# A change to a kernel

A Trainium2 kernel in raw Bass. Each change is traced through the code before it is run; then its result is given, and at the end why.

## The inputs

From the reference program:

~~~python
D_MODEL = 1024
BATCH = 1
SEQ = 512
DEPTH = 2
HEAD_DIM = 64
GM_GROUPS = 4
GM_CHUNK = 128
GM_WIDTH = GM_GROUPS * HEAD_DIM
DA_HEADS = 4
DA_QK_DIM = HEAD_DIM // 2
DA_V_DIM = HEAD_DIM
DA_QK_WIDTH = DA_HEADS * 2 * DA_QK_DIM
DA_WIDTH = DA_HEADS * DA_V_DIM
NSA_HEADS = 8
NSA_KV_GROUPS = 2
NSA_WIDTH = NSA_HEADS * HEAD_DIM
NSA_KV_WIDTH = NSA_KV_GROUPS * HEAD_DIM
CMP_LEN = 32
CMP_STRIDE = 16
CMP_HIDDEN = 256
SLC_LEN = 64
SLC_TOPK = 16
WIN = 512
FORCE_BONUS = 1000.0
Q_BLOCK = 128
SLC_Q_BLOCK = 64
D_FF = 2816
ROPE_THETA = 10000.0
EPS = 1e-6
N_MOD = 9
D_MIX = GM_WIDTH + DA_WIDTH + NSA_WIDTH
IN_WIDTHS = (GM_WIDTH, GM_WIDTH,
             DA_QK_WIDTH, DA_QK_WIDTH, DA_WIDTH,
             NSA_WIDTH, NSA_KV_WIDTH, NSA_KV_WIDTH, NSA_KV_WIDTH,
             NSA_KV_WIDTH, NSA_KV_WIDTH, NSA_KV_WIDTH, 3 * NSA_HEADS)
D_IN = 2 * GM_WIDTH + 2 * DA_QK_WIDTH + DA_WIDTH + NSA_WIDTH + 6 * NSA_KV_WIDTH + 3 * NSA_HEADS
DEPTH_2 = 1
D_MIX_2 = D_MODEL
def setup_inputs(seed=0):
    out = dict(first_inputs(seed))
    for name, value in second_inputs(seed + 1).items():
        if name != "x":
            out[name + "_2"] = value
    return out
def setup_inputs(seed=0):
    import zlib
    import numpy as np
    out = dict(_drawn_inputs(seed))
    spreads = {}
    factors = {'gm_ln_g': 5.217, 'da_lambda': 8.0, 'da_sub_g': 4.984, 'nsa_cmp_pe': 28.253}
    for name, (base, spread) in spreads.items():
        noise = np.random.default_rng([zlib.crc32(name.encode()), seed]).standard_normal(out[name].shape)
        drawn = base * np.exp(spread * noise) if base else spread * noise
        out[name] = __import__('jax').numpy.asarray(drawn.astype(out[name].dtype))
    for name, factor in factors.items():
        out[name] = (out[name] * factor).astype(out[name].dtype)
    return out
~~~

## The kernel

This version passes the check below. Parts that the changes do not touch are left out, as marked.

~~~python
import math
from contextlib import ExitStack
import numpy as np
import concourse.bass as bass
from concourse import mybir
F32 = mybir.dt.float32
U32 = mybir.dt.uint32
F32R = mybir.dt.float32r
BF16 = mybir.dt.bfloat16
ALU = mybir.AluOpType
ACT = mybir.ActivationFunctionType
X = mybir.AxisListType.X
P = 128
D = 1024
S = 512
L = 2
KD = D // P
TT = S // P
FF = 2816
KF = FF // P
HD = 64
NC = (S - 32) // 16 + 1
# ... lines 23 to 35 left out
P_BADA, P_NG, P_LNG, P_BS, P_SUBG, P_LAMV, P_PE, P_ALL = 0, 72, 96, 352, 608, 609, 737, 769
# ... lines 37 to 39 left out
class Chain:
# ... lines 41 to 48 left out
    def wait(self):
        self.eng.wait_ge(self.sem, self.base + self.n)
        if self.passed is not None:
            self.eng.sem_inc(self.passed, 1)
# ... lines 53 to 55 left out
    def leave(self, turns):
        assert self.n == self.per, (self.n, self.per)
        self.base, self.n = 0, self.outer + turns * self.per
def semaphores(nc, ctx, names):
    sems = {}
    for n in names.split():
        n, _, many = n.partition("*")
        own = [ctx.enter_context(nc.semaphore(f"{n}{k}" if many else n)) for k in range(int(many or 1))]
        sems[n] = own if many else own[0]
    return sems
def clear(nc, sems):
    with nc.Block() as block:
        @block.sync
        def _(sp):
            for own in sems.values():
# ... lines 71 to 94 stand in the diff
        with nc.Block() as block:
# ... lines 96 to 117 stand in the diff
                for k in range(KD):
# ... lines 119 to 129 stand in the diff
                    pool.wait_ge(M["w_hi"], n + 1)
                    nc.gpsimd.tensor_tensor(T.wlo[:, n], T.wraw[:, n % 2], T.whi[:, n].bitcast(F32),
                                            ALU.subtract).then_inc(M["w_lo"], 1)
            @block.tensor
            def _(pe):
                pe.wait_ge(M["lc_const"], 16)
                for k in range(KD):
                    pe.wait_ge(M["n_sq"], k + 1)
                    nc.tensor.matmul(psN[:, :], T.const[:, C_ONES:C_ONES + P], sq[:, k % 2], start=k == 0,
                                     stop=k == KD - 1).then_inc(M["n_sum"], 1)
            @block.vector
            def _(dve):
                link = Chain(dve, M["m_ch"])
                link.add(nc.vector.memset(T.eps[:, 0:1], EPS))
# ... lines 144 to 158 stand in the diff
Q_SEMS = "n_sq n_acc n_sum n_root n_rstd "
class Stream:
    def __init__(self, nc, T, M, first):
        self.nc, self.T, self.M, self.first = nc, T, M, first
    def ahead(self, sp=None, act=None, pool=None, pe=None):
        if sp is not None:
            for j in range(2):
                sp.sem_inc(self.M["w_in"][j], 32)
        if act is not None:
            act.sem_inc(self.M["w_hi"], 3)
        if pool is not None:
            pool.sem_inc(self.M["w_lo"], 5)
        if pe is not None:
            pe.sem_inc(self.M["w_mm"], 4)
    def load(self, sp, i, j):
        sp.wait_ge(self.M["w_lo"], i * 4 + j + 1)
        sp.dma_start(self.T.wraw[:, j % 2], self.T.d["wts"][self.first + i * 4 + j]).then_inc(self.M["w_in"][j % 2], 16)
    def landed(self, sp, n):
        sp.wait_ge(self.M["w_in"][n % 2], 16 * (n // 2) + 16)
    def round(self, act, i, j):
        act.wait_ge(self.M["w_in"][j % 2], i * 32 + 16 * (j // 2) + 16)
        act.wait_ge(self.M["w_mm"], i * 4 + j + 1)
        self.nc.scalar.activation(self.T.whi[:, j % 4], self.T.wraw[:, j % 2], ACT.Copy).then_inc(self.M["w_hi"], 1)
    def rest(self, pool, i, j):
        pool.wait_ge(self.M["w_hi"], i * 4 + j + 1)
        self.nc.gpsimd.tensor_tensor(self.T.wlo[:, j % 4], self.T.wraw[:, j % 2], self.T.whi[:, j % 4].bitcast(F32),
                                     ALU.subtract).then_inc(self.M["w_lo"], 1)
    def products(self, j, c, out, xh, xl, first, last):
        w = slice(c * P, (c + 1) * P)
        hi, lo = self.T.whi[:, j % 4, w], self.T.wlo[:, j % 4, w]
# ... lines 189 to 202 stand in the diff
            pe.wait_ge(x_split, k + 1)
            for j in range(2):
                mm = self.products(j, k, out[:, j], xh[:, k], xl[:, k], k == 0, k == KD - 1)
                if k == KD - 1:
                    mm.then_inc(self.M["w_mm"], 1)
class Sums:
    def __init__(self, nc, T, M, acc, sq, ps):
        self.nc, self.T, self.M, self.acc, self.sq, self.ps = nc, T, M, acc, sq, ps
    def square(self, act, o, done):
        act.wait_ge(done, o + 1)
        if o >= 3:
            act.wait_ge(self.M["n_acc"], o - 2)
        out = self.acc if o == 0 else self.sq[:, o % 2]
        self.nc.scalar.activation(out, self.T.xT[:, o], ACT.Square).then_inc(self.M["n_sq"], 1)
    def add(self, pool, o):
        pool.wait_ge(self.M["n_sq"], o + 1)
# ... lines 219 to 221 left out
    def total(self, pe):
        ones = self.T.const[:, C_ONES:C_ONES + P]
        pe.wait_ge(self.M["n_acc"], KD - 2)
        self.nc.tensor.matmul(self.ps, ones, self.acc, start=True, stop=False)
        pe.wait_ge(self.M["n_sq"], KD)
        self.nc.tensor.matmul(self.ps, ones, self.sq[:, (KD - 1) % 2], start=False, stop=True).then_inc(self.M["n_sum"], 1)
    def root(self, act):
        act.wait_ge(self.M["n_sum"], 1)
        self.nc.scalar.activation(self.T.rstd[:, :], self.ps, ACT.Sqrt, bias=self.T.eps[:, 0:1]).then_inc(self.M["n_root"], 1)
    def rstd(self, dve):
        dve.wait_ge(self.M["n_root"], 1)
        self.nc.vector.reciprocal(self.T.rstd[:, :], self.T.rstd[:, :]).then_inc(self.M["n_rstd"], 1)
class Weights:
    def __init__(self, nc, ctx, M, tag, kt, w_of):
        self.nc, self.M, self.kt, self.w_of = nc, M, kt, w_of
        self.raw = ctx.enter_context(nc.sbuf_tensor("wraw" + tag, [P, 4, kt * P], F32))
        self.hi = ctx.enter_context(nc.sbuf_tensor("whi" + tag, [P, 2, kt * P], F32R))
        self.lo = ctx.enter_context(nc.sbuf_tensor("wlo" + tag, [P, 2, kt * P], F32R))
    def load(self, sp, i, j):
        sp.wait_ge(self.M["w_lo"], i * 4 + j + 1)
        sp.dma_start(self.raw[:, j], self.w_of(i, j)).then_inc(self.M["w_in"][j], 16)
    def round(self, act, i, j):
        act.wait_ge(self.M["w_in"][j], i * 16 + 16)
        act.wait_ge(self.M["w_mm"], i * 4 + j + 1)
        self.nc.scalar.activation(self.hi[:, j % 2], self.raw[:, j], ACT.Copy).then_inc(self.M["w_hi"], 1)
    def rest(self, pool, i, j):
        pool.wait_ge(self.M["w_hi"], i * 4 + j + 1)
        self.nc.gpsimd.tensor_tensor(self.lo[:, j % 2], self.raw[:, j], self.hi[:, j % 2].bitcast(F32),
                                     ALU.subtract).then_inc(self.M["w_lo"], 1)
    def first(self, step, eng):
        step(eng, 0, 0)
        step(eng, 0, 1)
    def others(self, step, eng, turns):
        if turns > 1:
            with eng.Fori(0, turns - 1) as i:
# ... lines 257 to 262 left out
    def times(self, pe, i, j, out, xh, xl, k0=0, first=True, last=True, x_split=None):
        pe.wait_ge(self.M["w_lo"], i * 4 + j + 5)
        hi, lo = self.hi[:, j % 2], self.lo[:, j % 2]
        for k in range(self.kt):
            w = slice(k * P, (k + 1) * P)
            if x_split is not None and j == 0:
                pe.wait_ge(x_split, k0 + k + 1)
            self.nc.tensor.matmul(out, hi[:, w], xh[:, k0 + k], start=first and k == 0, stop=False)
            self.nc.tensor.matmul(out, hi[:, w], xl[:, k0 + k], start=False, stop=False)
            mm = self.nc.tensor.matmul(out, lo[:, w], xh[:, k0 + k], start=False, stop=last and k == self.kt - 1)
        mm.then_inc(self.M["w_mm"], 1)
N_SEMS = "n_u n_hi n_lo "
def norm_split(nc, T, M, u, hi, lo, gain, shift, act=None, dve=None):
    slots = u.shape[1]
    for k in range(KD + 1):
        if act is not None and k < KD:
            act.wait_ge(M["n_u"], k + 1)
            nc.scalar.activation(hi[:, k], u[:, k % slots], ACT.Identity, bias=shift[:, k:k + 1]).then_inc(M["n_hi"], 1)
        if dve is not None:
            if k < KD:
                if slots == 2 and k >= 2:
                    dve.wait_ge(M["n_lo"], k - 1)
                nc.vector.scalar_tensor_tensor(u[:, k % slots], T.xT[:, k], gain[:, k:k + 1], T.rstd[:, :],
                                               ALU.mult, ALU.mult).then_inc(M["n_u"], 1)
            if k:
                dve.wait_ge(M["n_hi"], k)
                nc.vector.scalar_tensor_tensor(lo[:, k - 1], u[:, (k - 1) % slots], shift[:, k - 1:k],
                                               hi[:, k - 1].bitcast(F32), ALU.add,
                                               ALU.subtract).then_inc(M["n_lo"], 1)
def split(nc, M, x, hi, lo, act=None, dve=None, W=None):
    for k in range(KD):
        if act is not None:
            if k == 3:
                W.first(W.round, act)
            nc.scalar.activation(hi[:, k], x[:, k], ACT.Copy).then_inc(M["x_hi"], 1)
        if dve is not None:
            dve.wait_ge(M["x_hi"], k + 1)
            nc.vector.tensor_tensor(lo[:, k], x[:, k], hi[:, k].bitcast(F32), ALU.subtract).then_inc(M["x_lo"], 1)
FFN_T, PROJ_T, OUT_T = 2 * KF + 3 * KD, NZ, KD
LAYER_T = 2 * FFN_T + PROJ_T + OUT_T
def ffn(nc, T, layer, which):
    m = 2 * which
    shift, gain = T.mod[:, 24 * m:24 * m + 8], T.gain[:, 8 * m:8 * m + 8]
# ... lines 306 to 323 stand in the diff
        wrow = sb("m_wrow", [P, 3, 2, D])
        prod = sb("m_prod", [P, D])
        ps = ctx.enter_context(nc.psum_tensor("f_ps" + str(which), [P, 4, S], F32))
        psD = ctx.enter_context(nc.psum_tensor("f_psD" + str(which), [P, 2, S], F32))
        psN = ctx.enter_context(nc.psum_tensor("f_psN" + str(which), [P, S], F32))
        W = Stream(nc, T, M, layer * LAYER_T + (FFN_T + PROJ_T + OUT_T if which else 0))
        Q = Sums(nc, T, M, a32[:, 0], sg, psN[:, :])
        norm = (nc, T, M, sg, hh, hl, gain, shift)
        with nc.Block() as block:
# ... lines 333 to 339 stand in the diff
                    sp.dma_start(T.par[:, :], T.d["par"][1 - layer]).then_inc(M["f_par"], 16)
                for n in range(UP, UP + 3):
                    W.load(sp, n // 4, n % 4)
                rows = 0
                for o in range(KD):
                    while rows < dots // 2 and 2 * rows < sum(split[:o + 1]):
# ... lines 346 to 352 stand in the diff
                    for n in range(UP + 3 + 3 * o, min(UP + 6 + 3 * o, FFN_T + 4)):
                        W.load(sp, n // 4, n % 4)
                W.load(sp, (FFN_T + 3) // 4, 3)
                for n in (2, 3):
                    W.landed(sp, FFN_T + n)
            @block.gpsimd
            def _(pool):
                W.ahead(pool=pool)
                with pool.Fori(0, KF // 2) as i:
                    W.rest(pool, i, 3)
                    for j in range(3):
                        W.rest(pool, i + 1, j)
                for o in range(KD):
                    for n in range(UP + 3 + 3 * o, UP + 6 + 3 * o):
                        W.rest(pool, n // 4, n % 4)
# ... lines 368 to 370 left out
            def _(act):
                W.ahead(act=act)
                norm_split(*norm, act=act)
                def silu(i, g):
                    act.wait_ge(M["w_mm"], i * 4 + 2 * g + 5)
                    act.wait_ge(M["f_prod"], i * 2 + g + 1)
                    nc.scalar.activation(sg[:, g], ps[:, 2 * g], ACT.Silu).then_inc(M["f_silu"], 1)
                with act.Fori(0, KF // 2) as i:
# ... lines 379 to 384 left out
                if not which:
                    act.wait_ge(M["f_lam"], 1)
                    nc.scalar.activation(lt[:, 0:2], lt[:, 0:2], ACT.Exp).then_inc(M["f_exp"], 1)
                nc.scalar.activation(lt[:, 3:4], T.eps[:, 0:1], ACT.Sqrt).then_inc(M["f_pre"], 1)
                for o in range(KD):
                    for n in range(UP + 3 + 3 * o, UP + 6 + 3 * o):
                        W.round(act, n // 4, n % 4)
                    Q.square(act, o, M["f_res"])
                Q.root(act)
            @block.tensor
            def _(pe):
                W.ahead(pe=pe)
                W.pair(pe, ps, hh, hl, M["n_lo"])
                for j in (2, 3):
                    W.times(pe, 0, j, ps[:, j], hh, hl)
                with pe.Fori(1, KF // 2) as i:
                    for j in range(4):
                        pe.wait_ge(M["f_prod"], i * 2 + j // 2 + 1)
                        W.times(pe, i, j, ps[:, j], hh, hl)
                for o in range(KD):
                    if o >= 2:
# ... lines 406 to 429 stand in the diff
                        link(nc.vector.tensor_tensor_reduce(prod[:, 0:32], lv[:, 64 * h:64 * h + 32],
                                                            lv[:, 64 * h + 32:64 * h + 64], 1.0, 0.0,
                                                            ALU.mult, ALU.add, lt[:, h:h + 1]))
                    nc.vector.memset(lt[:, 2:3], 0.0).then_inc(M["f_lam"], 1)
                d = 0
                for o in range(KD):
# ... lines 436 to 442 stand in the diff
                        link(nc.vector.tensor_tensor(lt[:, 2:3], lt[:, 0:1], lt[:, 1:2], ALU.subtract))
                        link(nc.vector.tensor_tensor(T.lam[:, 0:1], lt[:, 2:3],
                                                     T.const[:, bass.ds(layer * 2 + C_LAM, 1)], ALU.add))
# ... lines 446 to 456 stand in the diff
                                                   ALU.add).then_inc(M["f_res"], 1)
                Q.rstd(dve)
        clear(nc, M)
def proj(nc, T, layer):
    with ExitStack() as ctx:
        M = semaphores(nc, ctx, N_SEMS + S_SEMS + "n_h p_rope p_wt p_out p_tmm p_tout")
        sb = lambda n, s, t=F32: ctx.enter_context(nc.sbuf_tensor(n, s, t))
        h = sb("p_h", [P, KD, S])
        hh = sb("p_hh", [P, KD, S], F32R)
        hl = sb("p_hl", [P, KD, S], F32R)
        wt = sb("p_wt", [P, KD, NTOK])
        W = Stream(nc, T, M, layer * LAYER_T + FFN_T)
        psZ = ctx.enter_context(nc.psum_tensor("p_psZ", [P, 4, S], F32))
        psT = ctx.enter_context(nc.psum_tensor("p_psT", [P, 2, S], F32))
        chunks = ((0, 512), (512, NTOK - 512))
        shift = T.mod[:, 24:32]
        norm = (nc, T, M, h, hh, hl, T.gain[:, 8:16], shift)
        with nc.Block() as block:
            @block.sync
            def _(sp):
                W.ahead(sp=sp)
                for j in range(4):
                    W.load(sp, 1, j)
                sp.dma_start(wt[:, :, :], T.d["wtok"][layer]).then_inc(M["p_wt"], 16)
                sp.dma_start(T.rope[:, :], T.d["rope"]).then_inc(M["p_rope"], 16)
                for i in range(2, NZ // 4 + 1):
                    for j in range(4):
                        W.load(sp, i, j)
# ... lines 485 to 493 left out
            def _(act):
                W.ahead(act=act)
                norm_split(*norm, act=act)
                for n in range(3, PROJ_T + 3):
                    W.round(act, n // 4, n % 4)
                    if n - 3 < KD:
                        k = n - 3
                        act.wait_ge(M["n_lo"], k + 1)
                        nc.scalar.activation(h[:, k], h[:, k], ACT.Identity, bias=shift[:, k:k + 1]).then_inc(M["n_h"], 1)
            @block.tensor
            def _(pe):
                W.ahead(pe=pe)
                W.pair(pe, psZ, hh, hl, M["n_lo"])
                for n in range(2, PROJ_T):
                    if n >= 4:
                        pe.wait_ge(M["p_out"], n - 3)
                    W.times(pe, n // 4, n % 4, psZ[:, n % 4], hh, hl)
# ... lines 511 to 521 left out
            def _(dve):
                norm_split(*norm, dve=dve)
                for n in range(PROJ_T):
                    dve.wait_ge(M["w_mm"], n + 5)
                    nc.vector.tensor_scalar(T.z[:, n], psZ[:, n % 4], T.const[:, C_SCALE + n:C_SCALE + n + 1], None,
# ... lines 527 to 532 left out
def rope_gate_cmp(nc, T, layer):
    with ExitStack() as ctx:
        M = semaphores(nc, ctx, "r_w r_rot r_rope r_ch r_var r_root r_tri r_vn r_gelu r_v r_sg r_sgo r_sig "
                          "c_pe c_zero c_mm1 c_silu c_tr c_hid c_mm2 c_k c_rot c_fin c_ch")
        sb = lambda n, s: ctx.enter_context(nc.sbuf_tensor(n, s, F32))
# ... lines 538 to 548 left out
        kt = sb("c_kt", [P, 2, NC])
# ... lines 550 to 556 left out
        with nc.Block() as block:
# ... lines 558 to 564 left out
            def _(pool):
                made = 0
                for kv, z in ((0, KC), (1, VC)):
                    for g in range(2):
                        src = T.z[:, z + g, :].rearrange("p (c l two) -> p l c two", two=2, l=8)
                        for par in range(2):
                            rows = slice(64 * par, 64 * par + 64)
                            for lo in range(2):
# ... lines 573 to 575 left out
                                col = P_PE + 16 * kv + 8 * lo
# ... lines 577 to 585 left out
            def _(act):
# ... lines 587 to 591 left out
                nc.scalar.activation(st[:, 1], st[:, 1], ACT.Sqrt).then_inc(M["r_root"], 1)
# ... lines 593 to 643 left out
            def _(dve):
# ... lines 645 to 648 left out
                nc.vector.tensor_copy(T.maskb[:, 0:P], T.const[:, C_IDENT:C_IDENT + P]).then_inc(M["c_zero"], 1)
                nc.vector.tensor_copy(T.maskb[:, P:2 * P], T.const[:, C_MASK:C_MASK + P]).then_inc(M["c_zero"], 1)
# ... lines 651 to 700 left out
                for g in range(2):
                    rows = slice(64 * g, 64 * g + 64)
# ... lines 703 to 714 left out
def soft_attention(nc, T):
# ... lines 716 to 720 left out
    SLOTS = 4
# ... lines 722 to 726 left out
    with ExitStack() as ctx:
        M = semaphores(nc, ctx, "a_s a_nm a_e a_pr a_ch a_t a_te a_pv a_o "
                                "a_cs a_cm a_ce a_cp a_ct a_cte a_gate b_sq b_sum b_root b_wide b_mm b_y")
        sb = lambda n, s: ctx.enter_context(nc.sbuf_tensor(n, s, F32))
# ... lines 731 to 741 left out
        rstd = sb("a_rstd", [P, 16])
# ... lines 743 to 750 left out
        with nc.Block() as block:
# ... lines 752 to 853 left out
            def _(act):
                def exps(g):
# ... lines 856 to 860 left out
                    for h in range(2):
                        nc.scalar.activation(pb[:, g % SLOTS, h, 0:n], psS[:, g % 2, h, 0:n], ACT.Exp,
                                             bias=nm[:, g % SLOTS, h:h + 1], scale=1.0,
# ... lines 864 to 874 left out
                for g in range(G + 2):
# ... lines 876 to 888 left out
                    if t == 0 and u == 6:
                        act.wait_ge(M["b_sum"], 1)
                        nc.scalar.activation(root[:, :], psC[:, SUM0:SUM0 + 16], ACT.Sqrt,
                                             bias=T.eps[:, 0:1]).then_inc(M["b_root"], 1)
            @block.vector
            def _(dve):
# ... lines 895 to 906 left out
                def weigh(g):
# ... lines 908 to 912 left out
                    if da:
                        link(nc.vector.tensor_tensor(rc[:, q, 1:2], rc[:, q, 1:2], T.lam[:, 0:1], ALU.mult))
                        link(nc.vector.tensor_scalar(pb[:, q, 1, 0:n], pb[:, q, 1, 0:n], rc[:, q, 1:2], None, ALU.mult))
                        nc.vector.scalar_tensor_tensor(pb[:, q, 0, 0:n], pb[:, q, 0, 0:n], rc[:, q, 0:1],
                                                       pb[:, q, 1, 0:n], ALU.mult,
                                                       ALU.subtract).then_inc(M["a_pr"], 1)
# ... lines 919 to 924 left out
                def cmp_maxima(t):
# ... lines 926 to 936 left out
                    nc.vector.tensor_tensor(csv, csv, top, ALU.subtract).then_inc(M["a_cm"], 1)
# ... lines 938 to 983 left out
def out_proj(nc, T, at, first, tag):
    with ExitStack() as ctx:
        M = semaphores(nc, ctx, S_SEMS + Q_SEMS + "x_hi x_lo o_res o_pre")
# ... lines 987 to 991 left out
        W = Stream(nc, T, M, at)
        ps = ctx.enter_context(nc.psum_tensor("o_ps" + tag, [P, 4, S], F32))
        psN = ctx.enter_context(nc.psum_tensor("o_psN" + tag, [P, S], F32))
        Q = Sums(nc, T, M, acc[:, :], sq, psN[:, :])
        ends = OUT_T + 3 if first else OUT_T
        with nc.Block() as block:
# ... lines 998 to 1006 left out
            def _(act):
# ... lines 1008 to 1011 left out
                if first:
                    nc.scalar.activation(pre[:, :], T.eps[:, 0:1], ACT.Sqrt).then_inc(M["o_pre"], 1)
# ... lines 1014 to 1042 left out
            def _(dve):
                split(nc, M, T.y, yh, yl, dve=dve)
                for o in range(KD):
                    dve.wait_ge(M["w_mm"], o + 5)
# ... lines 1047 to 1056 left out
def proj2(nc, T):
    with ExitStack() as ctx:
        M = semaphores(nc, ctx, S_SEMS + "x_f x_hi x_lo p_wt p_out p_tmm p_tout")
        sb = lambda n, s, t=F32: ctx.enter_context(nc.sbuf_tensor(n, s, t))
        wt = sb("p2_wt", [P, KD, 256])
        xh = sb("p2_xh", [P, KD, S], F32R)
        xl = sb("p2_xl", [P, KD, S], F32R)
        W = Stream(nc, T, M, L * LAYER_T)
        psZ = ctx.enter_context(nc.psum_tensor("p2_psZ", [P, 4, S], F32))
        psT = ctx.enter_context(nc.psum_tensor("p2_psT", [P, 2, S], F32))
        with nc.Block() as block:
# ... lines 1068 to 1079 left out
            def _(act):
                W.ahead(act=act)
                for k in range(KD):
                    act.wait_ge(M["x_f"], k + 1)
                    nc.scalar.activation(xh[:, k], T.xT[:, k], ACT.Copy).then_inc(M["x_hi"], 1)
# ... lines 1085 to 1108 left out
            def _(dve):
                for k in range(KD + 1):
                    if k < KD:
                        nc.vector.scalar_tensor_tensor(T.xT[:, k], T.xT[:, k], T.q1[:, Q_FG + k:Q_FG + k + 1],
                                                       T.rstd[:, :], ALU.mult, ALU.mult).then_inc(M["x_f"], 1)
                    if k:
                        dve.wait_ge(M["x_hi"], k)
                        nc.vector.tensor_tensor(xl[:, k - 1], T.xT[:, k - 1], xh[:, k - 1].bitcast(F32),
                                                ALU.subtract).then_inc(M["x_lo"], 1)
# ... lines 1118 to 1124 left out
def convs(nc, T):
# ... lines 1126 to 1128 left out
    with ExitStack() as ctx:
        M = semaphores(nc, ctx, "v_w v_sig v_pad v_ch v_conv v_mu v_sq v_var v_root v_cen v_nrm v_pool v_pmm "
                               "v_diag v_u v_dmm v_pc v_cp v_win v_sc")
        sb = lambda n, s: ctx.enter_context(nc.sbuf_tensor(n, s, F32))
# ... lines 1133 to 1135 left out
        rstd = sb("v_rstd", [P, S])
# ... lines 1137 to 1141 left out
        first = sb("v_first", [P, 2, 16])
# ... lines 1143 to 1145 left out
        psD = ctx.enter_context(nc.psum_tensor("v_psD", [P, 2, S], F32))
        psM = ctx.enter_context(nc.psum_tensor("v_psM", [P, 2, S], F32))
        psP = ctx.enter_context(nc.psum_tensor("v_psP", [P, 2, S], F32))
        q1 = T.q1
        with nc.Block() as block:
# ... lines 1151 to 1175 left out
            def _(act):
# ... lines 1177 to 1195 left out
                for a in range(2):
                    nc.scalar.activation(T.y[:, a], h[:, a], ACT.Silu, scale=q1[:, Q_NG + a:Q_NG + a + 1],
                                         bias=q1[:, Q_NB + a:Q_NB + a + 1])
# ... lines 1199 to 1272 left out
def stick_attention(nc, T):
# ... lines 1274 to 1276 left out
    with ExitStack() as ctx:
        M = semaphores(nc, ctx, "k_st k_vst k_s k_z k_abs k_exp k_ln k_ch k_cst k_add k_sp k_sub k_w k_lw "
                               "k_p k_t k_te k_pv k_o")
        sb = lambda n, s: ctx.enter_context(nc.sbuf_tensor(n, s, F32))
# ... lines 1281 to 1295 left out
        with nc.Block() as block:
# ... lines 1297 to 1324 left out
            def _(pe):
# ... lines 1326 to 1328 left out
                with pe.Fori(0, 2) as t:
                    pe.wait_ge(M["k_st"], t * 2 + 2 + 1)
                    for r in range(H):
                        rows = slice(64 * r, 64 * r + 64)
# ... lines 1333 to 1336 left out
                    for r in range(H):
                        rows = slice(64 * r, 64 * r + 64)
# ... lines 1339 to 1358 left out
            def _(act):
# ... lines 1360 to 1362 left out
                with act.Fori(0, 2) as t:
                    for r in range(H):
# ... lines 1365 to 1381 left out
                        for i in range(TT):
                            n = P * (i + 1)
                            act.wait_ge(M["k_exp"], b + i + 1)
                            nc.scalar.activation(e[:, r, i, 0:n], e[:, r, i, 0:n], ACT.Ln,
                                                 bias=1.0).then_inc(M["k_ln"], 1)
                    for r in range(H):
                        b = t * H * TT + r * TT
                        for i in range(TT):
                            n = P * (i + 1)
                            act.wait_ge(M["k_lw"], b + i + 1)
                            nc.scalar.activation(e[:, r, i, 0:n], cum[:, r, i, 0:n], ACT.Exp,
                                                 bias=tot[:, r, i:i + 1]).then_inc(M["k_p"], 1)
# ... lines 1394 to 1441 left out
def layer_norm_features(nc, T):
    with ExitStack() as ctx:
        M = semaphores(nc, ctx, "l_mu l_cen l_sq l_sum l_root l_r l_t l_x")
        sb = lambda n, s: ctx.enter_context(nc.sbuf_tensor(n, s, F32))
        sq = sb("l_sqb", [P, 2, S])
        tmp = sb("l_tmp", [P, 2, S])
        rstd = sb("l_rstd", [P, S])
        ps = ctx.enter_context(nc.psum_tensor("l_ps", [P, 2, S], F32))
        ones = T.const[:, C_ONES:C_ONES + P]
        with nc.Block() as block:
# ... lines 1452 to 1461 left out
            def _(act):
# ... lines 1463 to 1469 left out
                for k in range(KD):
                    act.wait_ge(M["l_t"], k + 1)
                    nc.scalar.activation(T.xT[:, k], tmp[:, k % 2], ACT.Identity,
                                         scale=T.q1[:, Q_L1G + k:Q_L1G + k + 1],
                                         bias=T.q1[:, Q_L1B + k:Q_L1B + k + 1]).then_inc(M["l_x"], 1)
# ... lines 1475 to 1487 left out
def peer_keys(nc, T):
    with ExitStack() as ctx:
        M = semaphores(nc, ctx, W_SEMS + "x_hi x_lo e_keys e_passed e_q e_sc e_top e_ch e_x e_xo")
        sb = lambda n, s, t=F32: ctx.enter_context(nc.sbuf_tensor(n, s, t))
# ... lines 1492 to 1496 left out
        xh = sb("e_xh", [P, KD, S], F32R)
        xl = sb("e_xl", [P, KD, S], F32R)
        W = Weights(nc, ctx, M, "e", KD, lambda i, j: T.d["wq"][i * 4 + j])
# ... lines 1500 to 1516 left out
                pe.sem_inc(M["w_mm"], 2)
# ... lines 1518 to 1636 left out
def peer_experts(nc, T):
    G, SETS = 4, 4
    NG = NSEL // (G * SETS)
    W = G * SETS
    assert NG == PH
    RING = W - 2
    with ExitStack() as ctx:
        M = semaphores(nc, ctx, f"g_idx g_passed g_passed_v g_x g_uv*{W} g_dot g_gelu g_w g_diag "
                                "g_mm g_r g_ln g_al g_ch g_free g_cp g_rt g_out g_fin h_dif h_exp h_pick h_zero")
        sb = lambda n, s, t=F32: ctx.enter_context(nc.sbuf_tensor(n, s, t))
# ... lines 1647 to 1652 left out
        prod = sb("g_prod", [P, D])
# ... lines 1654 to 1794 left out
def build(nc, d):
    T = Tensors()
    T.d = d
    with ExitStack() as ctx:
        sb = lambda n, s: ctx.enter_context(nc.sbuf_tensor(n, s, F32))
        T.const = sb("const", [P, C_ALL])
        T.xT = sb("xT", [P, KD, S])
        T.q1 = sb("q1", [P, Q_ALL])
        T.eps = sb("eps", [P, 2])
        T.zero = sb("zero", [P, P])
        with ExitStack() as cw:
            T.wraw = cw.enter_context(nc.sbuf_tensor("wraw", [P, 2, D], F32))
            T.whi = cw.enter_context(nc.sbuf_tensor("whi", [P, 4, D], F32R))
            T.wlo = cw.enter_context(nc.sbuf_tensor("wlo", [P, 4, D], F32R))
            T.rstd = cw.enter_context(nc.sbuf_tensor("rstd", [P, S], F32))
# ... lines 1810 to 1823 left out
        T.crow = s1("crow", [P, D])
        T.par = s1("par", [P, P_ALL])
        T.mod = s1("mod", [P, 72])
        T.gain = s1("gain", [P, 24])
        T.raw = s1("raw", [P, 72])
        T.lam = s1("lam", [P, 2])
# ... lines 1830 to 1848 left out
    sb = lambda n, s, t=F32: ctx.enter_context(nc.sbuf_tensor(n, s, t))
    T.xtok = sb("xtok", [P, TT, D])
    T.idx = sb("idx", [P, TT * PH + LEAD, TOP], U32)
    T.gates = sb("gates", [P, TT * PH + LEAD, TOP])
    T.topv = sb("topv", [P, 2 * (TT * PH + LEAD), TOP])
    T.topi = sb("topi", [P, 2 * (TT * PH + LEAD), TOP])
# ... lines 1855 to 1898 left out
def layouts(i):
# ... lines 1900 to 1905 left out
    par = np.zeros((L, P, P_ALL), np.float32)
    for l in range(L):
# ... lines 1908 to 1912 left out
        par[l, :, P_SUBG] = np.tile(i["da_sub_g"][l], 2)
# ... lines 1914 to 1939 left out
                stream.append(tiles(i["w_in"][l], zc))
# ... lines 1941 to 1946 left out
def second_layouts(i, a):
    c = np.ascontiguousarray
    r = np.arange
    q1 = np.zeros((P, Q_ALL), np.float32)
# ... lines 1951 to 1977 left out
~~~

## The check

Each version is built for the chip and then run in the instruction-level simulator with its race detector on. The run must end, and the outputs must be finite and agree with the reference within bounds. A version can fail by a data race, a semaphore race, a deadlock, NaN or inf, wrong values, a read of memory that it has not written, or a refusal by the build. The simulator fills memory that was never written with NaN and refuses most reads of bytes that still belong to an earlier tile.

## Change 1, to the kernel above

~~~diff
--- before.py
+++ after.py
@@ -71,24 +71,24 @@
                 for s in own if isinstance(own, list) else [own]:
                     sp.sem_clear(s)
 def modulate(nc, T, link, n):
-    c = slice(24 * n, 24 * n + 24)
-    link(nc.vector.tensor_tensor(T.mod[:, c], T.raw[:, c], T.par[:, P_BADA + 24 * n:P_BADA + 24 * n + 24], ALU.add))
+    c = slice(24 * n, 24 * n + 16)
+    link(nc.vector.tensor_tensor(T.mod[:, c], T.raw[:, c], T.par[:, P_BADA + 24 * n:P_BADA + 24 * n + 16], ALU.add))
     link(nc.vector.scalar_tensor_tensor(T.gain[:, 8 * n:8 * n + 8], T.mod[:, 24 * n + 8:24 * n + 16], 1.0,
                                         T.par[:, P_NG + 8 * n:P_NG + 8 * n + 8], ALU.add, ALU.mult))
+def modulate_gate(nc, T, link, n):
+    c = slice(24 * n + 16, 24 * n + 24)
+    link(nc.vector.tensor_tensor(T.mod[:, c], T.raw[:, c], T.par[:, P_BADA + 24 * n + 16:P_BADA + 24 * n + 24], ALU.add))
     if n != 1:
-        link(nc.vector.tensor_scalar(T.mod[:, 24 * n + 16:24 * n + 24], T.mod[:, 24 * n + 16:24 * n + 24], 0.5, None,
-                                     ALU.mult))
-def mod_dot(nc, T, dve, M, row, prod, col, d):
-    if d:
-        dve.wait_ge(M["m_dot"], d)
-    nc.vector.tensor_tensor_reduce(prod, row, T.crow[:, :], 1.0, 0.0, ALU.mult, ALU.add,
-                                   T.raw[:, col + d:col + d + 1]).then_inc(M["m_dot"], 1)
+        link(nc.vector.tensor_scalar(T.mod[:, c], T.mod[:, c], 0.5, None, ALU.mult))
+def mod_dot(nc, T, dve, M, row, prod, out, d):
+    dve.wait_ge(M["m_dot"], d + 1)
+    nc.vector.tensor_tensor_reduce(prod, row, T.crow[:, :], 1.0, 0.0, ALU.mult, ALU.add, out).then_inc(M["m_dot"], 1)
 def first_modulation(nc, T):
-    RING = 6
+    ROWS = 8
     with ExitStack() as ctx:
-        M = semaphores(nc, ctx, "lc_c lc_silu lc_const lc_x lc_par m_row*6 m_dot m_ch n_sq n_sum n_root n_rstd "
+        M = semaphores(nc, ctx, "lc_c lc_silu lc_const lc_x lc_par m_row*8 m_dot m_ch n_sq n_sum n_root n_rstd "
                                 "w_in*2 w_hi w_lo")
-        wrow = ctx.enter_context(nc.sbuf_tensor("m0_wrow", [P, RING, 2, D], F32))
+        wrow = ctx.enter_context(nc.sbuf_tensor("m0_wrow", [P, ROWS, 2, D], F32))
         prod = ctx.enter_context(nc.sbuf_tensor("m0_prod", [P, D], F32))
         sq = ctx.enter_context(nc.sbuf_tensor("m0_sq", [P, 2, S], F32))
         psN = ctx.enter_context(nc.psum_tensor("m0_psN", [P, S], F32))
@@ -96,22 +96,23 @@
             @block.sync
             def _(sp):
                 sp.dma_start(T.crow[:, :], T.d["c"]).then_inc(M["lc_c"], 16)
-                for j in range(12):
-                    if j >= RING:
-                        sp.wait_ge(M["m_dot"], 2 * (j - RING) + 2)
-                    sp.dma_start(wrow[:, j % RING], T.d["ada"][0, j]).then_inc(M["m_row"][j % RING], 16)
+                for j in range(ROWS):
+                    if j == 2:
+                        sp.dma_start(T.xT[:, :, :], T.d["xT"]).then_inc(M["lc_x"], 16)
+                    if j == 4:
+                        sp.dma_start(T.const[:, :], T.d["const"]).then_inc(M["lc_const"], 16)
+                    if j == 6:
+                        for n in range(2):
+                            sp.dma_start(T.wraw[:, n], T.d["wts"][n]).then_inc(M["w_in"][n], 16)
+                        sp.dma_start(T.par[:, :], T.d["par"][0]).then_inc(M["lc_par"], 16)
+                    sp.dma_start(wrow[:, j], T.d["ada"][0, j]).then_inc(M["m_row"][j], 16)
+                sp.dma_start(T.q1[:, :], T.d["q1"]).then_inc(M["lc_par"], 16)
                 for n in (2, 3):
                     sp.wait_ge(M["w_lo"], n - 1)
                     sp.dma_start(T.wraw[:, n % 2], T.d["wts"][n]).then_inc(M["w_in"][n % 2], 16)
                 sp.wait_ge(M["w_in"][1], 32)
             @block.scalar
             def _(act):
-                nc.scalar.dma_start(T.const[:, :], T.d["const"]).then_inc(M["lc_const"], 16)
-                nc.scalar.dma_start(T.xT[:, :, :], T.d["xT"]).then_inc(M["lc_x"], 16)
-                nc.scalar.dma_start(T.par[:, :], T.d["par"][0]).then_inc(M["lc_par"], 16)
-                nc.scalar.dma_start(T.q1[:, :], T.d["q1"]).then_inc(M["lc_par"], 16)
-                for n in range(2):
-                    nc.scalar.dma_start(T.wraw[:, n], T.d["wts"][n]).then_inc(M["w_in"][n], 16)
                 act.wait_ge(M["lc_c"], 16)
                 nc.scalar.activation(T.crow[:, :], T.crow[:, :], ACT.Silu).then_inc(M["lc_silu"], 1)
                 act.wait_ge(M["lc_x"], 16)
@@ -119,11 +120,11 @@
                     if k >= 2:
                         act.wait_ge(M["n_sum"], k - 1)
                     nc.scalar.activation(sq[:, k % 2], T.xT[:, k], ACT.Square).then_inc(M["n_sq"], 1)
+                act.wait_ge(M["n_sum"], KD)
+                nc.scalar.activation(T.rstd[:, :], psN[:, :], ACT.Sqrt, bias=T.eps[:, 0:1]).then_inc(M["n_root"], 1)
                 for n in range(3):
                     act.wait_ge(M["w_in"][n % 2], 16 * (n // 2) + 16)
                     nc.scalar.activation(T.whi[:, n], T.wraw[:, n % 2], ACT.Copy).then_inc(M["w_hi"], 1)
-                act.wait_ge(M["n_sum"], KD)
-                nc.scalar.activation(T.rstd[:, :], psN[:, :], ACT.Sqrt, bias=T.eps[:, 0:1]).then_inc(M["n_root"], 1)
             @block.gpsimd
             def _(pool):
                 for n in range(3):
@@ -144,15 +145,17 @@
                 link.add(nc.vector.memset(T.eps[:, 1:2], LN_EPS))
                 link(nc.vector.memset(T.zero[:, :], 0.0))
                 dve.wait_ge(M["lc_silu"], 1)
-                for d in range(24):
+                dve.sem_inc(M["m_dot"], 1)
+                for d in range(2 * ROWS):
                     j = d // 2
-                    dve.wait_ge(M["m_row"][j % RING], 16 * (j // RING) + 16)
-                    mod_dot(nc, T, dve, M, wrow[:, j % RING, d % 2], prod[:, :], 0, d)
-                dve.wait_ge(M["m_dot"], 24)
+                    if d == 2 * ROWS - 2:
+                        dve.wait_ge(M["n_root"], 1)
+                        nc.vector.reciprocal(T.rstd[:, :], T.rstd[:, :]).then_inc(M["n_rstd"], 1)
+                    dve.wait_ge(M["m_row"][j], 16)
+                    mod_dot(nc, T, dve, M, wrow[:, j, d % 2], prod[:, :], T.raw[:, d:d + 1], d)
+                dve.wait_ge(M["m_dot"], 2 * ROWS + 1)
                 dve.wait_ge(M["lc_par"], 32)
                 modulate(nc, T, link, 0)
-                dve.wait_ge(M["n_root"], 1)
-                nc.vector.reciprocal(T.rstd[:, :], T.rstd[:, :]).then_inc(M["n_rstd"], 1)
         clear(nc, M)
 W_SEMS = "w_in*4 w_hi w_lo w_mm "
 S_SEMS = "w_in*2 w_hi w_lo w_mm "
@@ -189,14 +192,16 @@
         self.nc.tensor.matmul(out, hi, xh, start=first, stop=False)
         self.nc.tensor.matmul(out, hi, xl, start=False, stop=False)
         return self.nc.tensor.matmul(out, lo, xh, start=False, stop=last)
-    def times(self, pe, i, j, out, xh, xl, k0=0, kt=KD, first=True, last=True, x_split=None):
+    def slices(self, pe, i, j, out, xh, xl, k0, kt, first, last, x_split):
         pe.wait_ge(self.M["w_lo"], i * 4 + j + 3)
         for c in range(kt):
             k = k0 + c
             if x_split is not None:
                 pe.wait_ge(x_split, k + 1)
-            mm = self.products(j, c, out, xh[:, k], xl[:, k], first and c == 0, last and c == kt - 1)
+            mm = self.products(j, c, out, xh[k], xl[k], first and c == 0, last and c == kt - 1)
         mm.then_inc(self.M["w_mm"], 1)
+    def times(self, pe, i, j, out, xh, xl):
+        self.slices(pe, i, j, out, [xh[:, k] for k in range(KD)], [xl[:, k] for k in range(KD)], 0, KD, True, True, None)
     def pair(self, pe, out, xh, xl, x_split):
         pe.wait_ge(self.M["w_lo"], 4)
         for k in range(KD):
@@ -306,18 +311,29 @@
     gate = T.mod[:, 48 * which + 16:48 * which + 24]
     UP = 2 * KF
     PIECES = ((0, 8), (8, 7), (15, 7))
-    col0, dots = (0, 24) if which else (24, 48)
+    EARLY = 0 if which else 7
+    col0, dots = (0, 16) if which else (16 + 4 * EARLY, 56 - 4 * EARLY)
     mod_layer = 1 - layer if which else layer
-    split = (4, 4, 4, 4, 4, 4, 0, 0) if which else (7, 7, 7, 7, 7, 7, 6, 0)
+    split = (3, 3, 3, 3, 2, 2, 0, 0) if which else (4, 4, 4, 4, 4, 4, 4, 0)
+    KL = 16
     with ExitStack() as ctx:
         M = semaphores(nc, ctx, N_SEMS + S_SEMS + Q_SEMS + "f_silu f_prod f_ahi f_act f_res f_par f_ch f_lam f_exp f_pre "
-                                                           "m_row*3 m_dot")
+                                                           "m_row*3 m_early*2 m_dot m_raw")
         sb = lambda n, s, t=F32: ctx.enter_context(nc.sbuf_tensor(n + str(which), s, t))
-        ah = sb("f_ah", [P, KF, S], F32R)
-        al = sb("f_al", [P, KF, S], F32R)
+        ah = sb("f_ah", [P, KL, S], F32R)
+        al = sb("f_al", [P, KL, S], F32R)
+        with ExitStack() as c2:
+            ahe = c2.enter_context(nc.sbuf_tensor("f_ahe" + str(which), [P, KF - KL, S], F32R))
+            ale = c2.enter_context(nc.sbuf_tensor("f_ale" + str(which), [P, KF - KL, S], F32R))
+        with ExitStack() as c2:
+            erow = c2.enter_context(nc.sbuf_tensor("m_erow" + str(which), [P, 2, 2, D], F32))
+            eprod = c2.enter_context(nc.sbuf_tensor("m_eprod" + str(which), [P, D], F32))
+        c3 = ctx.enter_context(ExitStack())
+        c3.enter_context(nc.sbuf_tensor("f_hold" + str(which), [P, 2 * (KF - KL), S], F32R))
         sg = sb("f_sg", [P, 2, S])
         a32 = sb("f_a32", [P, 2, S])
         lt = sb("f_lt", [P, 4])
+        some = sb("m_some", [P, 4])
         with ExitStack() as c2:
             hh = c2.enter_context(nc.sbuf_tensor("f_hh" + str(which), [P, KD, S], F32R))
             hl = c2.enter_context(nc.sbuf_tensor("f_hl" + str(which), [P, KD, S], F32R))
@@ -333,7 +349,16 @@
             @block.sync
             def _(sp):
                 W.ahead(sp=sp)
-                with sp.Fori(1, KF // 2) as i:
+                if EARLY:
+                    for g in range(2):
+                        sp.dma_start(erow[:, g], T.d["ada"][mod_layer, 8 + g]).then_inc(M["m_early"][g], 16)
+                    with sp.Fori(1, EARLY) as i:
+                        for j in range(4):
+                            W.load(sp, i, j)
+                        for g in range(2):
+                            sp.wait_ge(M["m_dot"], i * 4 + 2 * g - 1)
+                            sp.dma_start(erow[:, g], T.d["ada"][mod_layer, i * 2 + 8 + g]).then_inc(M["m_early"][g], 16)
+                with sp.Fori(max(EARLY, 1), KF // 2) as i:
                     for j in range(4):
                         W.load(sp, i, j)
                 if which:
@@ -346,7 +371,7 @@
                         if rows < 3:
                             sp.wait_ge(M["w_mm"], UP + 4)
                         else:
-                            sp.wait_ge(M["m_dot"], 2 * (rows - 3) + 2)
+                            sp.wait_ge(M["m_dot"], 4 * EARLY + 2 * (rows - 3) + 3)
                         sp.dma_start(wrow[:, rows % 3], T.d["ada"][mod_layer, col0 // 2 + rows]
                                      ).then_inc(M["m_row"][rows % 3], 16)
                         rows += 1
@@ -406,24 +431,44 @@
                         pe.wait_ge(M["f_res"], o - 1)
                     for c, (k0, kt) in enumerate(PIECES):
                         n = UP + 3 * o + c
-                        W.times(pe, n // 4, n % 4, psD[:, o % 2], ah, al, k0=k0, kt=kt, first=c == 0, last=c == 2,
-                                x_split=M["f_act"] if o == 0 else None)
+                        hi = [ah[:, k] if k < KL else ahe[:, k - KL] for k in range(KF)]
+                        lo = [al[:, k] if k < KL else ale[:, k - KL] for k in range(KF)]
+                        W.slices(pe, n // 4, n % 4, psD[:, o % 2], hi, lo, k0, kt, c == 0, c == 2,
+                                 M["f_act"] if o == 0 else None)
                 Q.total(pe)
             @block.vector
             def _(dve):
                 dve.sem_inc(M["f_prod"], 2)
                 norm_split(*norm, dve=dve)
-                with dve.Fori(0, KF // 2) as i:
+                dve.sem_inc(M["m_dot"], 1)
+                def gated(i, g, hi, lo):
+                    dve.wait_ge(M["f_silu"], i * 2 + g + 1)
+                    dve.wait_ge(M["w_mm"], i * 4 + 2 * g + 6)
+                    nc.vector.tensor_tensor(a32[:, g], sg[:, g], ps[:, 2 * g + 1], ALU.mult).then_inc(M["f_prod"], 1)
+                    dve.wait_ge(M["f_prod"], i * 2 + g + 3)
+                    nc.vector.tensor_copy(hi, a32[:, g]).then_inc(M["f_ahi"], 1)
+                    dve.wait_ge(M["f_ahi"], i * 2 + g + 1)
+                    nc.vector.tensor_tensor(lo, a32[:, g], hi.bitcast(F32), ALU.subtract).then_inc(M["f_act"], 1)
+                if EARLY:
+                    with dve.Fori(0, EARLY) as i:
+                        for g in range(2):
+                            gated(i, g, ah[:, i * 2 + g], al[:, i * 2 + g])
+                            dve.wait_ge(M["m_early"][g], i * 16 + 16)
+                            for h in range(2):
+                                mod_dot(nc, T, dve, M, erow[:, g, h], eprod[:, :], some[:, 2 * g + h:2 * g + h + 1],
+                                        i * 4 + 2 * g + h)
+                        dve.wait_ge(M["m_dot"], i * 4 + 5)
+                        nc.vector.tensor_copy(T.raw[:, bass.ds(i * 4 + 16, 4)], some[:, :]).then_inc(M["m_raw"], 1)
+                        dve.wait_ge(M["m_raw"], i + 1)
+                with dve.Fori(EARLY, KL // 2) as i:
                     for g in range(2):
-                        dve.wait_ge(M["f_silu"], i * 2 + g + 1)
-                        dve.wait_ge(M["w_mm"], i * 4 + 2 * g + 6)
-                        nc.vector.tensor_tensor(a32[:, g], sg[:, g], ps[:, 2 * g + 1], ALU.mult).then_inc(M["f_prod"], 1)
-                        dve.wait_ge(M["f_prod"], i * 2 + g + 3)
-                        nc.vector.tensor_copy(ah[:, i * 2 + g], a32[:, g]).then_inc(M["f_ahi"], 1)
-                        dve.wait_ge(M["f_ahi"], i * 2 + g + 1)
-                        nc.vector.tensor_tensor(al[:, i * 2 + g], a32[:, g], ah[:, i * 2 + g].bitcast(F32),
-                                                ALU.subtract).then_inc(M["f_act"], 1)
+                        gated(i, g, ah[:, i * 2 + g], al[:, i * 2 + g])
+                with dve.Fori(KL // 2, KF // 2) as i:
+                    for g in range(2):
+                        gated(i, g, ahe[:, i * 2 + g - KL], ale[:, i * 2 + g - KL])
                 link = Chain(dve, M["f_ch"])
+                if not which:
+                    modulate_gate(nc, T, link, 0)
                 if not which:
                     lv = T.par[:, P_LAMV:P_LAMV + 128]
                     for h in range(2):
@@ -436,7 +481,8 @@
                     for _ in range(split[o]):
                         j = d // 2
                         dve.wait_ge(M["m_row"][j % 3], 16 * (j // 3) + 16)
-                        mod_dot(nc, T, dve, M, wrow[:, j % 3, d % 2], prod[:, :], col0, d)
+                        mod_dot(nc, T, dve, M, wrow[:, j % 3, d % 2], prod[:, :], T.raw[:, col0 + d:col0 + d + 1],
+                                4 * EARLY + d)
                         d += 1
                     if o == 2 and not which:
                         dve.wait_ge(M["f_exp"], 1)
@@ -446,11 +492,13 @@
                         link(nc.vector.tensor_tensor(T.lam[:, 1:2], T.par[:, P_SUBG:P_SUBG + 1],
                                                      T.const[:, bass.ds(layer * 2 + C_LAM + 1, 1)], ALU.mult))
                     if o == KD - 1:
-                        dve.wait_ge(M["m_dot"], dots)
+                        dve.wait_ge(M["m_dot"], 4 * EARLY + dots + 1)
                         if which:
                             dve.wait_ge(M["f_par"], 16)
                         for n in (0,) if which else (1, 2):
                             modulate(nc, T, link, n)
+                            if n:
+                                modulate_gate(nc, T, link, n)
                     dve.wait_ge(M["w_mm"], UP + 3 * o + 7)
                     x = T.xT[:, o]
                     nc.vector.scalar_tensor_tensor(x, psD[:, o % 2], gate[:, o:o + 1], x, ALU.mult,
~~~

### Trace

1. Hunks in order.
- `modulate` narrows to 16 columns. `modulate_gate` takes the other 8. `mod_dot` now waits `d + 1` and takes `out`.
- `first_modulation`: `wrow` has 8 rows, `m_row*8`, 16 dots; all DMAs are on SP; Sqrt and reciprocal move earlier.
- `Stream.times` splits into `slices` (lists of slices) and a plain `times`.
- `ffn`: `EARLY`, `col0`, `dots` and `split` change; `ah/al` hold 16 chunks, `ahe/ale` 6; `erow/eprod` share the latter's bytes; `some`, `m_early*2` and `m_raw` are added.
- SP gets an early row loop. PE picks chunks from two tensors. DVE has three loops, a gate modulation and shifted `m_dot` counts.

2. Column coverage. `first_modulation` makes raw 0..15 (d = 0..15, rows 0..7). In `ffn` 0, early row `i * 2 + 8 + g` runs over 8..21 for i = 0..6, and the copy at `i * 4 + 16` fills columns 16..43. The late part has `col0` = 16 + 28 = 44 and `dots` = 28, so columns 44..71 from rows 22..35; `split` sums to 7·4 = 28. In `ffn` 1, `dots` = 16 and `split` = 12 + 4 = 16, for columns 0..15 of the next layer. All 72 columns have a writer.

3. Who makes the gates? Gate 0, `T.mod[:, 16:24]`, is no longer made in `first_modulation` or in `ffn` 1. `ffn` 0 runs `modulate_gate(nc, T, link, 0)` after the gated loops, and its raw 16..23 come from early trips 0 and 1. `T.par` then holds this layer's rows, loaded by `ffn` 1 or by `first_modulation`. The first residual comes after further links and `w_mm` waits. Gates 1 and 2 follow under `if n:`, and the 0.5 factor still skips only n = 1.

4. `first_modulation` semaphores. `sem_inc` brings `m_dot` to 1; dot d waits d + 1; after dot 15 it is 17 = `2 * ROWS + 1`. Each `m_row[j]` has one DMA, waited at 16. `lc_par` gets par and q1, waited at 32. `w_in[0]` gets its second DMA only after `w_lo` >= 1, thus after the first was consumed; `w_in[1]` likewise at 2. No two DMAs share a partial count except par and q1, whose full total is waited for.

5. Can the moved reciprocal block? DVE at d = 14 waits `n_root`, which needs `n_sum` = 8, hence const and xT. SP issues both without a wait, and PE and ACT do not wait on DVE dots. `T.rstd` is written by ACT, then read under `n_root`. The Sqrt reads `T.eps`, which DVE sets at its start. No printed ACT wait names that memset, neither before nor after: the removed order waited on `n_sum`, `w_in` only. The moved instruction keeps the same `n_sum >= KD` wait, so no ordering is lost; the memset precedes eight DMA-fed squares by a wide margin. This stays a small residual doubt.

6. Shared bytes in `ffn`. `ahe` + `ale` = 2·6·2048 = 24576 bytes. `erow` = 2·2·4096 = 16384, plus `eprod` 4096 = 20480, which fits inside. `f_hold` reserves 12·2048 = 24576, so `sg` and later tensors start beyond both. The first `ahe` write is at i = 8. The last early trip, i = 6, waits `m_dot >= 29`, so all 28 dots have finished reading `erow` and writing `eprod`; every `erow` DMA was waited by `m_early` up to 6·16 + 16 = 112. SP sends exactly 7 DMAs per slot, and none comes later. The overlay is closed.

7. `erow` reuse. For i = 1, g = 0 SP waits `1*4 + 0 - 1 = 3`: initial 1 plus dots 0 and 1, the readers of slot 0. For g = 1 it waits 5, dots 2 and 3. For i = 6, g = 1 it waits 25: 1 + 24 dots, the last being dot 23 from trip 5. Dots are serialised by their own waits, so a count names one set of dots.

8. `some` and raw. Dots write columns 0..3 of `some`; the copy waits `i * 4 + 5`, and trip 0 reaches 1 + 4 = 5. The next trip's writes follow `dve.wait_ge(M["m_raw"], i + 1)`. The Trainium skill's VectorE page warns that DRAIN does not make a same-engine read-after-write safe; both directions here have a semaphore. The last copy is awaited too, so `modulate_gate` reads finished columns.

9. Could SP's new wait stop the weight stream? At trip i SP loads tiles (i, 0..3), then waits for trip i-1's dots. Those need `w_mm >= (i-1)*4 + 8` and silu of i-1, fed by tiles 4(i-1)..4(i-1)+3, loaded one SP trip earlier. For i = 1, load(1, 3) needs `w_lo` >= 8: start 5 plus rests (0,3), (1,0), (1,1). Round (1,1) needs `w_mm` >= 6, which is `pair`'s two increments on 4. None of these needs a later row. For i = 6 the picture is the same, and SP then enters `Fori(7, 11)`. Whatever order ACT's unprinted body gives rounds and silu inside a trip, tiles (i, ·) are already requested before the row wait. No cycle.

10. Gated loops. `which` = 0: trips 0..6, 7, then 8..10; `which` = 1: 0..7, then 8..10. Counters `i * 2 + g + 3` and the rest still use the global i. The `ahe` index is 2i + g - 16, giving 0..5. PE's list picks `ahe[:, k - 16]` for k = 16..21 and waits `f_act >= k + 1`, whose increments come in chunk order. `hi.bitcast(F32)` repeats the former operand, so types and engines are unchanged.

11. Late rows. Row r >= 3 waits `28 + 2(r-3) + 3`; for r = 3 this is 31 = 1 + 28 + 2, the dots of row 0. For r = 13, 51 = 1 + 28 + 22, through row 10. At o = 1 SP loads rows 2 and 3, and row 3 needs only dots of o = 0, whose rows 0 and 1 are present. At o = 2, row 5 needs dot 5 in o = 1. With `which` = 1, o = 0 uses dots 0..2 and rows 0, 1; o = 2 brings rows 3, 4, and row 4 needs dot 3 from o = 1. The final wait is 57 or 17, both reached exactly. `wrow` still overlays `hh/hl` only after `w_mm >= UP + 4`.

12. `prod` after the lambda reductions: the first late dot's wait on 29 is already met, so it adds no order against the last lambda reduction. Before, dot 0 had no wait either; each lambda reduction goes through `link`, which waits on `f_ch` before DVE goes on.

13. Space and calls. The chunk buffers total 65536 + 24576 = 90112, as before; `some` adds 16 bytes per partition. `m0_wrow` grows to 65536, yet that scope stays below `ffn`'s. Printed `times` callers pass six arguments; `out_proj`'s PE lines are left out and cannot be checked.

14. Weighing. No fault follows from the printed lines. The riskiest new access is DVE's `ahe` write over `erow/eprod`, closed by `dve.wait_ge(M["m_dot"], i * 4 + 5)` and the `m_early` waits. Residual risks are runtime indexing at build and unseen callers. The forecast is a pass.

Verdict before the run: it passes the check (chance of passing: 85 in 100).

### Result

The version failed with a data race.

~~~text
RaceCondition: Single-core race (core 0)
READ(eps) without proper synchronization with prior op WRITE(eps) which is DVE instruction #1, but this READ is only synchronized with DVE instructions through #0.
Prior Instruction I-128 : DVE Memset out=[dt.float32@eps_set:[[2, 128], [1, 1]]] mode=Const constant=897988541  update:S[m_ch]++1
Current Instruction I-92 : ACT Activation wait:S[n_sum]>=8 out=[dt.float32@rstd_set:[[512, 128], [1, 512]]] in=[dt.float32@m0_psN_set:[[512, 128], [1, 512]], dt.float32@eps_set:[[2, 128], [1, 1]], 1, 0] func=ActivationFunctionType.Sqrt  update:S[n_root]++1
~~~

## Trying a fix

The message says that the ACT Sqrt, which waits for `n_sum` >= 8, reads `eps` with no order after DVE's first memset, which increments `m_ch`. Step 5 saw this missing wait but wrongly judged that no ordering was lost. Before the change, SP waited on `m_dot` in the row ring and only then issued weight tile 2. ACT's round n = 2 waited for that tile with `w_in[0]` >= 32, and Sqrt followed it, so the memset was ordered before it through SP. The change moved Sqrt ahead of the rounds and also removed the ring wait, so restoring the old position alone would not suffice. ACT needs a direct wait on `m_ch`. Three memsets increment it up to `link(nc.vector.memset(T.zero[:, :], 0.0))`, so 3 counts them all. No other printed read in this block has the slip.

~~~diff
--- before.py
+++ after.py
@@ -121,4 +121,5 @@
                         act.wait_ge(M["n_sum"], k - 1)
                     nc.scalar.activation(sq[:, k % 2], T.xT[:, k], ACT.Square).then_inc(M["n_sq"], 1)
+                act.wait_ge(M["m_ch"], 3)
                 act.wait_ge(M["n_sum"], KD)
                 nc.scalar.activation(T.rstd[:, :], psN[:, :], ACT.Sqrt, bias=T.eps[:, 0:1]).then_inc(M["n_root"], 1)
~~~

A count of 3 means that both `eps` memsets and the `zero` memset have completed. They depend on nothing from ACT, so no cycle arises. The next `m_ch` increments come from `modulate`, after DVE has waited for `n_root`, hence after this ACT wait. The count rests on `Chain` starting at zero, which is likely. The remaining risk is a second fault in the overlays or early rows of `ffn`, whose counts add up. Chance of passing: 86 in 100.

The patched version passed the check.

The pass confirms that ACT's missing order behind DVE's memset was the race and that the check finds no second fault behind it; the patched version was not run on a chip. The patch cures the fault. Its count of 3 also covers the `T.eps[:, 1:2]` and `T.zero` memsets, which Sqrt does not read, and it gives up no part of the change. That `Chain` starts at zero was guessed from left-out lines. No other printed place needs mending.

## Why change 1 failed

The rule that decides the case is in the Trainium skill's overview: engines run unsynchronized, and semaphores coordinate them. An operand is therefore ordered by a chain of waits from its writer, which may pass through a third engine and a DMA. Before the change SP's waits on `m_dot`, up to 12 at j = 11, supplied that chain.

The missing order is real on a chip. DVE issues the memset with no wait before it, while the Sqrt needs DMA-fed squares and eight matmuls, so a stale read there is improbable but not excluded; not run.

The trace in hindsight. Step 5 went wrong. It picked the right pair, then closed it with "the removed order waited on `n_sum`, `w_in` only" and "so no ordering is lost". It assumed that `w_in` carried nothing from DVE. Asking what SP waited for before it issued the DMA behind `w_in[0]` would have shown the path.

The step also argued from "a wide margin", which is timing and not an order. With no DVE-fed wait ahead of the new read, the race could be foretold from the printed lines. Step 14 then left out even the "small residual doubt" and named the `ahe` overlay as the riskiest access. Step 4 counted the semaphores correctly but did not list what the vanished `m_dot` waits had ordered. The counts in steps 7, 9 and 11 hold.

To carry over. When an instruction moves ahead of waits, or a ring grows until its reuse waits vanish, trace each operand's writer, constants such as a bias included, through the old waits transitively, DMA issue conditions too. Require a semaphore path to the new position from a writer on another engine, and accept no margin of time in its place.
